# A change to a kernel

A Trainium2 kernel in Tile for eight cores. Each change is traced through the code before it is run; then its result is given, and at the end why.

## The inputs

From the reference program:

~~~python
D_MODEL = 1024
BATCH = 1
SEQ = 256
DEPTH = 2
CHUNK = 64
N_MIXERS = 2
CONV_WIDTH = 31
HGRN_EXPAND = 128
HGRN_HEADS = D_MODEL // HGRN_EXPAND
HEAD_K = HGRN_EXPAND
HEAD_V = D_MODEL // HGRN_HEADS
FFN_DIM = 2816
N_EXPERTS = 8
TOP_K = 2
EXPERT_DIM = 3584
N_EVEN = (DEPTH + 1) // 2
N_ODD = DEPTH // 2
EPS = 1e-6
kernel_name = "hybrid_conformer_hgrn2_moe_trunk"
_drawn_inputs = setup_float32
def setup_float32(seed: int = 0) -> dict:
    key = jax.random.key(0)
    ks = jax.random.split(key, 24)
    d, f32 = D_MODEL, jnp.float32
    def nrm(k, shape, fan_in, scale=1.0):
        return jax.random.normal(k, shape, f32) * (scale * fan_in ** -0.5)
    def gain(k, shape):
        return 1.0 + 0.05 * jax.random.normal(k, shape, f32)
    def bias(k, shape):
        return 0.02 * jax.random.normal(k, shape, f32)
    return {
        "x": jax.random.normal(ks[0], (BATCH, SEQ, d), f32),
        "norm_g": gain(ks[1], (DEPTH, 4, d)),
        "conv_w_in": nrm(ks[2], (N_EVEN, d, 2 * d), d),
        "conv_b_in": bias(ks[3], (N_EVEN, 2 * d)),
        "conv_dw_w": nrm(ks[4], (N_EVEN, CONV_WIDTH, d), CONV_WIDTH),
        "conv_dw_b": bias(ks[5], (N_EVEN, d)),
        "conv_ln_g": gain(ks[6], (N_EVEN, d)),
        "conv_ln_b": bias(ks[7], (N_EVEN, d)),
        "conv_w_out": nrm(ks[8], (N_EVEN, d, d), d),
        "conv_b_out": bias(ks[9], (N_EVEN, d)),
        "hgrn_w_in": nrm(ks[10], (N_ODD, d, 4 * d), d),
        "hgrn_lower_bounds": 0.5 * jax.random.normal(ks[11], (DEPTH, d), f32),
        "hgrn_norm_g": gain(ks[12], (N_ODD, HEAD_V)),
        "hgrn_w_out": nrm(ks[13], (N_ODD, d, d), d),
        "ffn_w_gu": nrm(ks[14], (N_EVEN, d, 2 * FFN_DIM), d),
        "ffn_w_down": nrm(ks[15], (N_EVEN, FFN_DIM, d), FFN_DIM),
        "moe_router": nrm(ks[16], (N_ODD, d, N_EXPERTS), d),
        "moe_w_gu": nrm(ks[17], (N_ODD, N_EXPERTS, d, 2 * EXPERT_DIM), d),
        "moe_w_down": nrm(ks[18], (N_ODD, N_EXPERTS, EXPERT_DIM, d), EXPERT_DIM),
    }
def setup_float32(seed=0):
    import zlib
    import numpy as np
    out = dict(_drawn_inputs(seed))
    spreads = {}
    factors = {}
    for name, (base, spread) in spreads.items():
        noise = np.random.default_rng([zlib.crc32(name.encode()), seed]).standard_normal(out[name].shape)
        drawn = base * np.exp(spread * noise) if base else spread * noise
        out[name] = __import__('jax').numpy.asarray(drawn.astype(out[name].dtype))
    for name, factor in factors.items():
        out[name] = (out[name] * factor).astype(out[name].dtype)
    return out
def setup_inputs():
    return {k: jnp.asarray(v).astype(jnp.bfloat16) for k, v in setup_float32(0).items()}
~~~

## The kernel

This version passes the check below. Parts that the changes do not touch are left out, as marked.

~~~python
import numpy as np
import concourse.bass as bass
from concourse import mybir
ALL = ("core_a", "core_b", "hbm")
BF = mybir.dt.bfloat16
FH = mybir.dt.float16
F32 = mybir.dt.float32
AF = mybir.ActivationFunctionType
OP = mybir.AluOpType
LNEXP = "natural_log_exp_and_others"
SILU = "silu_and_others"
GROUPS = [list(range(8))]
EPS = 1e-6
TAPS = [w for i in range(13) for w in ((i, 18 + i) if i < 13 else ())] + list(range(13, 18))
T = 256
TL = 32
C = 256
def input_shard_spec():
    return {
        "conv_dw_w": (None, None, ALL),
        "conv_dw_b": (None, ALL),
        "hgrn_lower_bounds": (None, ALL),
        "hgrn_w_out": (None, ALL, None),
        "ffn_w_down": (None, ALL, None),
        "moe_w_gu": (None, ALL, None, None),
        "moe_w_down": (None, ALL, None, None),
    }
def decay_sums():
    a, t = np.arange(128)[:, None], np.arange(128)[None, :]
    out = np.zeros((128, 10, 128), np.float32)
    def halves(L):
        mid = t // (2 * L) * (2 * L) + L
        return (a >= mid) & (a <= t), (a < mid) & (a > t)
# ... lines 34 to 42 left out
    return out.astype(np.float16)
def _raw(inst):
    return getattr(inst, "ins", inst)
def kernel(tc, ins, outs):
    nc = tc.nc
    V, S, G, PE, SP = nc.vector, nc.scalar, nc.gpsimd, nc.tensor, nc.sync
    def gate(dma, inst):
        a, b = _raw(dma), _raw(inst)
        tc.add_manual_dep(a, b.name, mybir.DependencyInfo(mybir.DependencyClass.Sync, mybir.DependencyReason.DATA), reason="pace the weight loads")
    def paced(inst, loads):
        for o, a in loads:
            gate(SP.dma_start(out=o, in_=a), inst)
    def bcast(dst, src, kind, pattern):
        with tc.collective(replica_groups=GROUPS, shared_outs=[dst], sems=1) as cc:
            (r,) = cc.sems
            inc = cc.remote_dma_broadcast_einops(dst, src, remote_sem=r, **{kind: pattern})
            cc.wait_inc(r, inc, acquire=[dst])
            return cc.last_trigger
    pid = SP.partition_id()
# ... lines 62 to 66 left out
    ):
        def ps(shape, dt=F32):
            return psp.tile(shape, dt, name="ps", tag="ps")
        identb = per.tile([128, 128], BF, name="identb")
        identh = per.tile([128, 128], FH, name="identh")
        identf = per.tile([128, 128], F32, name="identf")
        onesm = per.tile([128, 128], BF, name="onesm")
        ones1 = per.tile([128, 128], BF, name="ones1")
        onesh = per.tile([128, 128], BF, name="onesh")
        epst = per.tile([128, 1], F32, name="epst")
        iota_c = per.tile([128, C], F32, name="iota_c")
        triu = per.tile([128, 128], BF, name="triu")
# ... lines 79 to 84 left out
        pj = pjp.tile([128, 128], F32, name="pj")
        def fill(n):
            for _ in range(n):
                PE.matmul(pj[:], onesm[:], onesm[:], start=True, stop=True)
        vec = per.tile([128, 128], F32, name="vec")
        hT = per.tile([128, 8, TL], F32, name="hT")
        eid = per.tile([128, 1], F32, name="eid")
        etab = nc.inline_tensor(np.arange(8, dtype=np.float32).reshape(8, 1), name="etab")
        ctab = nc.inline_tensor(decay_sums(), name="ctab")
        def gcol(l, n):
            c = (l * 4 + n) * 8
            return vec[:, c:c + 8].unsqueeze(2).to_broadcast([128, 8, TL])
        def rstd(out, mean_sq, n):
            tmp = (per.tile([128, TL], F32, name="rtmp", tag="rtmp") if n <= TL else big_tmp)
            S.activation(out=tmp[:, 0:n], in_=mean_sq, func=AF.Ln, bias=epst[:])
            return S.activation(out=out, in_=tmp[:, 0:n], func=AF.Exp, scale=-0.5)
        def v3(c):
            return vecb[:, c:c + 8].unsqueeze(2).to_broadcast([128, 8, TL])
        def tok(t, k, j=None):
            a = t[:, k] if j is None else t[:, k, 4 * j:4 * j + 4]
            return a.rearrange("p r t -> p (r t)")
        def flat(ap):
            return ap.rearrange("p a b -> p (a b)")
        gsrc = ins["moe_w_gu"][0, 0].rearrange("(m p) f -> p m f", p=128)
        dsrc = ins["moe_w_down"][0, 0].rearrange("(m p) f -> p m f", p=128)
        def gu_halves(tiles, j):
            return [(t[:, :, h * 512:(h + 1) * 512], gsrc[:, :, h * 3584 + i * 512:h * 3584 + (i + 1) * 512])
                    for i, t in ((j, tiles[j]),) for h in range(2)]
        wgu = [per.tile([128, 8, 1024], BF, name=f"wgu{j}") for j in range(4)]
        first = [l for j in range(4) for l in gu_halves(wgu, j)]
        with tc.sbuf_pool(name="early", bufs=1) as ea:
            wfg = ea.tile([128, 8, 704], BF, name="wfg")
            wfd = ea.tile([128, 3, 1024], BF, name="wfd")
            whi = ea.tile([128, 8, 512], BF, name="whi")
            who = ea.tile([128, 1024], BF, name="who")
            sg = ea.tile([128, T], F32, name="sg")
            hid = ea.tile([128, 3, T], FH, name="hid")
            fs, ee, l1, le, l2, qs, es, sq_, qq, so, os_, og, ro, big_tmp, eq0 = [ea.tile([128, T], F32, name=n) for n in ("fs", "ee", "l1", "le", "l2", "qs", "es", "sg_", "qq", "so", "os", "og", "ro", "bt", "eq0")]
            qd, kd, osq = [ea.tile([128, T], BF, name=n) for n in ("qd", "kd", "osq")]
            gl, lk = [ea.tile([128, 2, 128], FH, name=n) for n in ("gl", "lk")]
            ex = [ea.tile([128, 2, T], FH, name=f"ex{i}") for i in range(2)]
            vv = ea.tile([128, 2, 128], FH, name="vv")
            at = ea.tile([128, 3, 128], FH, name="at")
            on = ea.tile([128, T], FH, name="on")
            qls = {L: ea.tile([128, T // (2 * L), L], FH, name=f"ql{L}") for L in (16, 32, 64, 128)}
            cons = ea.tile([128, 10, 128], FH, name="cons")
            lbrow = ea.tile([128, 128], F32, name="lbrow")
            one = ea.tile([128, 1], F32, name="one")
            lbf = ea.tile([128, 128], F32, name="lbf")
            conv_pool = tc.sbuf_pool(name="conv", bufs=1, side="right")
            cv = conv_pool.__enter__()
            wout = cv.tile([128, 8, 1024], BF, name="wout")
            xt = cv.tile([128, 2, 1024], BF, name="xt")
            rows = cv.tile([128, 128], BF, name="rows")
            xo = cv.tile([TL, 1024], BF, name="xo")
            win = cv.tile([128, 8, 256], BF, name="win")
            diag = cv.tile([128, 31, 128], BF, name="diag")
            rowb = cv.tile([32, 128], BF, name="rowb")
            brow = cv.tile([1, 1024], BF, name="brow")
            V.memset(at[:, 0:2, :], 0.0)
            cmask = ea.tile([128, 128], F32, name="cmask")
            V.memset(rows[96:128, :], 0.0)
            V.memset(rowb[:], 0.0)
            for j in range(2):
                SP.dma_start(out=xt[:, j, :], in_=ins["x"][0, j * 128:(j + 1) * 128, :])
            S.dma_start(out=rows[0:64, :], in_=ins["norm_g"][:].rearrange("l n (m p) -> (l n m) p", p=128))
            S.dma_start(out=rows[64:95, :], in_=ins["conv_dw_w"][0])
            S.dma_start(out=rows[95:96, :], in_=ins["conv_dw_b"][:])
            SP.dma_start(out=rows[96:98, :], in_=ins["conv_b_in"][:].rearrange("o (h c) -> (o h) c", h=2)[:, bass.ds(pid * 128, 128)])
            S.preload_act_table_set(LNEXP)
            for h in (1, 0):
                SP.dma_start(out=win[:, :, h * 128:(h + 1) * 128],
                             in_=ins["conv_w_in"][0].rearrange("(m p) c -> p m c", p=128)[:, :, bass.ds(pid * 128 + h * 1024, 128)])
            SP.dma_start(out=rowb[0:8, :], in_=ins["conv_ln_g"][0].rearrange("(m p) -> m p", p=128))
            SP.dma_start(out=rowb[8:16, :], in_=ins["conv_ln_b"][0].rearrange("(m p) -> m p", p=128))
            SP.dma_start(out=rowb[16:18, :], in_=ins["hgrn_lower_bounds"][:])
            SP.dma_start(out=rowb[18:19, :], in_=ins["hgrn_norm_g"][:])
            SP.dma_start(out=xo[:], in_=ins["x"][0, bass.ds(pid * TL, TL), :])
            SP.dma_start(out=wout[:], in_=ins["conv_w_out"][0].rearrange("(m p) c -> p m c", p=128))
            SP.dma_start(out=brow[:], in_=ins["conv_b_out"][:])
            SP.dma_start(out=eid[:], in_=etab[bass.ds(pid, 1), :].to_broadcast([128, 1]))
            wr = per.tile([128, 8, 8], BF, name="wr")
            SP.dma_start(out=wr[:], in_=ins["moe_router"][0].rearrange("(m p) e -> p m e", p=128))
            SP.dma_start(out=cons[:], in_=ctab[:, :, :])
            ms = cv.tile([128, 2], F32, name="ms")
            rs = cv.tile([128, 2], F32, name="rs")
            junk = cv.tile([128, 1024], BF, name="junk")
            junk2 = cv.tile([128, 1024], BF, name="junk2")
            V.tensor_copy(out=identb[:], in_=identf[:])
            V.tensor_copy(out=identh[:], in_=identf[:])
            fill(22)
            tps = [ps([128, 4, T], BF) for _ in range(2)]
            for j in range(2):
# ... lines 178 to 180 left out
            PE.transpose(pv[:], rows[:], identb[:])
            S.activation(out=junk[:], in_=xt[:, 0, :], func=AF.Square, scale=1.0 / 32.0, accum_out=ms[:, 0:1])
            V.scalar_tensor_tensor(out=junk2[:], in0=xt[:, 1, :], scalar=1.0 / 1024.0, in1=xt[:, 1, :], op0=OP.mult, op1=OP.mult, accum_out=ms[:, 1:2])
            V.tensor_copy(out=vec[:], in_=pv[:])
            xnT = cv.tile([128, 8, T], FH, name="xnT")
            for m in range(0, 8, 2):
                V.tensor_scalar(out=xnT[:, m, :], in0=tps[0][:, m // 2, :], scalar1=vec[:, m:m + 1], scalar2=None, op0=OP.mult)
            for m in range(1, 8, 2):
                S.activation(out=xnT[:, m, :], in_=tps[1][:, m // 2, :], func=AF.Copy, scale=vec[:, m:m + 1])
            rstd(rs[:], ms[:], 2)
            S.preload_act_table_set(SILU)
            rl = cv.tile([128, 2, 128], F32, name="rl")
            rall0 = cv.tile([128, T], F32, name="rall0")
            for j in range(2):
                V.tensor_copy(out=rl[:, j, :], in_=rs[:, j:j + 1].to_broadcast([128, 128]))
            sm = per.tile([128, 8], F32, name="sm")
            vecb = cv.tile([128, 32], F32, name="vecb")
            def tap(e, w):
                e.tensor_scalar(out=diag[:, w, :], in0=identb[:], scalar1=vec[:, 64 + w:65 + w], scalar2=0.5, op0=OP.mult, op1=OP.mult)
            V.tensor_scalar(out=sm[:, 0:1], in0=vec[:, 97:98], scalar1=0.5, scalar2=None, op0=OP.mult)
# ... lines 201 to 214 left out
            th = cv.tile([128, T], F32, name="th")
            av = cv.tile([128, T], F32, name="av")
            upad = cv.tile([128, 30 + T], FH, name="upad")
# ... lines 218 to 229 left out
            V.tensor_tensor(out=sm[:, 1:2], in0=vecb[:, 17:18], in1=vecb[:, 16:17], op=OP.subtract)
            S.activation(out=sm[:, 2:3], in_=sm[:, 1:2], func=AF.Tanh, scale=0.5)
            S.preload_act_table_set(LNEXP)
            V.tensor_scalar(out=sm[:, 3:4], in0=sm[:, 2:3], scalar1=0.5, scalar2=0.5, op0=OP.mult, op1=OP.add)
            V.tensor_scalar(out=sm[:, 4:5], in0=sm[:, 2:3], scalar1=-0.5, scalar2=0.5, op0=OP.mult, op1=OP.add)
# ... lines 235 to 239 left out
            plb = ps([128, 128])
            PE.matmul(plb[:], lbf[:], identf[:], start=True, stop=True)
            S.copy(out=lbrow[:], in_=plb[:])
            yc = cv.tile([128, T], FH, name="yc")
            e0 = V.tensor_scalar(out=yc[:], in0=pc[:], scalar1=vec[:, 95:96], scalar2=None, op0=OP.add)
            paced(e0, [(wfg[:, :, h * 352:(h + 1) * 352], ins["ffn_w_gu"][0].rearrange("(m p) c -> p m c", p=128)[:, :, bass.ds(pid * 352 + h * 2816, 352)]) for h in range(2)]
                  + [(wfd[:, 0:2, :], ins["ffn_w_down"][0, 0:256, :].rearrange("(m p) c -> p m c", p=128)), (wfd[0:96, 2, :], ins["ffn_w_down"][0, 256:352, :])])
            ya = per.tile([128, 8, TL], FH, name="ya")
            bcast(ya[:], yc[:], "rearrange", "R p (S t) -> S p R t")
            G.iota(iota_c[:], pattern=[[1, C]], base=0, channel_multiplier=0, allow_small_or_imprecise_dtypes=True)
            G.memset(triu[:], 1.0)
            G.affine_select(out=triu[:], in_=triu[:], pattern=[[1, 128]], compare_op=OP.is_gt, fill=0.0, base=0, channel_multiplier=-1)
            G.memset(cmask[:], 1.0)
            G.affine_select(out=cmask[:], in_=cmask[:], pattern=[[1, 128]], compare_op=OP.is_ge, fill=0.0, base=0, channel_multiplier=-1)
            px = ps([128, 8, TL], BF)
            for m in range(8):
                PE.transpose(px[:, m, :], xo[:, m * 128:(m + 1) * 128], identb[0:TL, 0:TL])
            V.tensor_copy(out=hT[:], in_=px[:])
            fill(14)
            pm = ps([128, TL])
            for m in range(8):
                PE.matmul(pm[:], onesm[:], ya[:, m, :], start=(m == 0), stop=(m == 7))
            y0 = cv.tile([128, 8, TL], F32, name="y0")
            V.tensor_tensor(out=y0[:], in0=ya[:], in1=pm[:].unsqueeze(1).to_broadcast([128, 8, TL]), op=OP.subtract)
            ysq = cv.tile([128, 8, TL], BF, name="ysq")
            S.activation(out=ysq[:], in_=y0[:], func=AF.Square)
            yg = cv.tile([128, 8, TL], F32, name="yg")
            V.tensor_tensor(out=yg[:], in0=y0[:], in1=v3(0), op=OP.mult)
            fill(14)
            pvv = ps([128, TL])
            for m in range(8):
                PE.matmul(pvv[:], onesm[:], ysq[:, m, :], start=(m == 0), stop=(m == 7))
            rv = cv.tile([128, TL], F32, name="rv")
# ... lines 273 to 276 left out
            z = cv.tile([128, 8, TL], FH, name="z")
# ... lines 278 to 285 left out
            def msq(src, dst_rs, warm=8):
                sq = per.tile([128, 8, TL], BF, name="sq", tag="sq")
                S.activation(out=sq[:], in_=src, func=AF.Square)
                p = ps([128, TL])
                fill(warm)
                for m in range(8):
                    PE.matmul(p[:], onesm[:], sq[:, m, :], start=(m == 0), stop=(m == 7))
                return rstd(dst_rs[:], p[:], TL)
            def b3(r):
                return r[:].unsqueeze(1).to_broadcast([128, 8, TL])
            def residual(u, l, n, out):
                r = per.tile([128, TL], F32, name="rr", tag="rr")
                ug = per.tile([128, 8, TL], F32, name="ug", tag="ug")
                msq(u, r)
                V.tensor_tensor(out=ug[:], in0=u, in1=gcol(l, n), op=OP.mult)
                V.tensor_tensor(out=ug[:], in0=ug[:], in1=b3(r), op=OP.mult)
                gb = lambda a: a.rearrange("p (g b) t -> p g b t", b=2)
                return V.tensor_tensor(out=out, in0=gb(hT[:]), in1=gb(ug[:]), op=OP.add)
            def residual_gather(u, l, n, l2, n2, loads, table=SILU):
                r = per.tile([128, TL], F32, name="rr", tag="rr")
                ug = per.tile([128, 8, TL], F32, name="ug", tag="ug")
                u2 = per.tile([128, 8, TL], F32, name="u2", tag="u2")
                hg = per.tile([128, 8, TL], F32, name="hg", tag="hg")
                hn = per.tile([128, 8, TL], FH, name="hn", tag="hn")
                V.tensor_tensor(out=hg[:], in0=hT[:], in1=gcol(l2, n2), op=OP.mult)
                msq(u, r)
                V.tensor_tensor(out=ug[:], in0=u, in1=gcol(l, n), op=OP.mult)
                V.tensor_tensor(out=u2[:], in0=ug[:], in1=gcol(l2, n2), op=OP.mult)
                V.tensor_tensor(out=u2[:], in0=u2[:], in1=b3(r), op=OP.mult)
                sent = V.tensor_tensor(out=hn[:], in0=hg[:], in1=u2[:], op=OP.add)
                dst = per.tile([128, 8, 8, TL], FH, name="ag", tag="ag")
                r2 = per.tile([128, TL], F32, name="r2", tag="r2")
                rall = per.tile([128, 8, TL], F32, name="rall", tag="rall")
                with tc.collective(replica_groups=GROUPS, shared_outs=[dst[:], rall[:]], sems=2) as cc:
                    i0 = cc.remote_dma_broadcast_einops(dst[:], hn[:], remote_sem=cc.sems[0], repeat="R p m t -> S p m R t")
                    V.tensor_tensor(out=ug[:], in0=ug[:], in1=b3(r), op=OP.mult)
                    V.tensor_tensor(out=hT[:], in0=hT[:], in1=ug[:], op=OP.add)
                    got = msq(hT[:], r2, 20)
                    if table != LNEXP:
                        S.preload_act_table_set(table)
                    i1 = cc.remote_dma_broadcast_einops(rall[:], r2[:], remote_sem=cc.sems[1], repeat="R p t -> S p R t")
                    cc.wait_inc(cc.sems[0], i0, acquire=[dst[:]])
                    cc.wait_inc(cc.sems[1], i1, acquire=[rall[:]])
                paced(got, loads)
                return dst, rall[:].rearrange("p r t -> p (r t)")
            def columns(rall):
                p = ps([128, 2])
                for j in range(2):
                    PE.matmul(p[:, j:j + 1], rall[0:1, j * 128:(j + 1) * 128], identf[0:1, 0:1], start=True, stop=True)
                c = per.tile([128, 2], F32, name="rcol", tag="rcol")
                V.tensor_copy(out=c[:], in_=p[:])
                return c
            def reduce_scatter(nk, lhs, rhs, loads, reg=None):
                part = per.tile([128, 8, T], FH, name="part", tag="part")
                dst = [per.tile([128, 8, 4, TL], FH, name=f"rsd{h}", tag=f"rsd{h}") for h in range(2)]
                with tc.collective(replica_groups=GROUPS, shared_outs=[d[:] for d in dst], sems=2) as cc:
                    inc = []
                    for h in range(2):
                        for q in range(2 * h, 2 * h + 2):
                            p = ps([128, 2, T])
                            for mm in range(2):
                                m = q * 2 + mm
                                for k in range(nk):
                                    if reg is not None and k:
                                        PE.matmul(p[:, mm, :].shape_from_register(reg), lhs(k, m), rhs(k).shape_from_register(reg), start=False, stop=True)
                                    else:
                                        PE.matmul(p[:, mm, :], lhs(k, m), rhs(k), start=(k == 0), stop=(k == nk - 1))
                            if q % 2:
                                last = V.tensor_copy(out=part[:, 2 * q:2 * q + 2, :], in_=p[:])
                            else:
                                S.copy(out=part[:, 2 * q:2 * q + 2, :], in_=p[:])
                        inc.append(cc.remote_dma_broadcast_einops(dst[h][:], part[:, 4 * h:4 * h + 4, :], remote_sem=cc.sems[h], rearrange="R p m (S t) -> S p R m t"))
                    for h in range(2):
                        cc.wait_inc(cc.sems[h], inc[h], acquire=[dst[h][:]])
                paced(last, loads)
                fill(24)
                p = ps([128, 8, TL])
                for h in range(2):
                    for r in range(8):
                        PE.matmul(flat(p[:, 4 * h:4 * h + 4, :]), identh[:], dst[h][:, r].rearrange("p m t -> p (m t)"), start=(r == 0), stop=(r == 7))
                return p
            conv_pool.__exit__(None, None, None)
            hg_loads = ([(whi[:, :, h * 128:(h + 1) * 128], ins["hgrn_w_in"][0].rearrange("(m p) c -> p m c", p=128)[:, :, bass.ds(pid * 128 + h * 1024, 128)]) for h in (0, 1, 3, 2)]
                        + [(who[:], ins["hgrn_w_out"][0])])
            mid_pool = tc.sbuf_pool(name="mid", bufs=1, side="right", reuse_waits="tile")
            mid = mid_pool.__enter__()
            wgu += [mid.tile([128, 8, 1024], BF, name=f"wgu{j}") for j in (4, 5)]
            first += [l for j in (4, 5) for l in gu_halves(wgu, j)]
            u1, rall = residual_gather(po[:], 0, 1, 0, 2, hg_loads + first[0:1])
            fill(16)
            FT = (128, 128, 96)
            up = [ea.tile([128, T], F32, name=f"up{i}") for i in range(2)]
            for j in range(3):
                n = FT[j]
                pg, pu = ps([128, T]), ps([128, T])
                for p, off in ((pg, 0), (pu, 352)):
                    for k in range(8):
                        PE.matmul(p[0:n, :], wfg[:, k, off + j * 128:off + j * 128 + n], tok(u1, k), start=(k == 0), stop=(k == 7))
                V.tensor_tensor(out=sg[0:n, :], in0=pg[0:n, :], in1=rall[0:n, :], op=OP.mult)
                S.activation(out=sg[0:n, :], in_=sg[0:n, :], func=AF.Silu)
                V.tensor_tensor(out=up[j % 2][0:n, :], in0=pu[0:n, :], in1=rall[0:n, :], op=OP.mult)
                V.tensor_tensor(out=hid[0:n, j, :], in0=sg[0:n, :], in1=up[j % 2][0:n, :], op=OP.mult)
            S.preload_act_table_set(LNEXP)
            fill(8)
            u = reduce_scatter(3, lambda k, m: wfd[0:FT[k], k, m * 128:(m + 1) * 128], lambda k: hid[0:FT[k], k, :], first[1:2])
            u2, rall = residual_gather(u[:], 0, 3, 1, 0, first[2:6], LNEXP)
            fill(16)
            pf, pvt = ps([128, 2, 128]), ps([128, 2, 128])
            pq, pog = ps([128, T]), ps([128, T])
            def proj(p, h):
                for k in range(8):
                    PE.matmul(p[:], whi[:, k, h * 128:(h + 1) * 128], tok(u2, k), start=(k == 0), stop=(k == 7))
            def proj_t(p, h):
                for j in range(2):
                    for k in range(8):
                        PE.matmul(p[:, j, :], tok(u2, k, j), whi[:, k, h * 128:(h + 1) * 128], start=(k == 0), stop=(k == 7))
            proj(pq, 0)
            proj_t(pf, 1)
            rcol = columns(rall)
            proj(pog, 3)
            proj_t(pvt, 2)
            f2 = lambda t: t[:].rearrange("p (j k) -> p j k", j=2)
            for j in range(2):
                V.tensor_scalar(out=f2(fs)[:, j, :], in0=pf[:, j, :], scalar1=rcol[:, j:j + 1], scalar2=-10.4, op0=OP.mult, op1=OP.max)
            V.tensor_tensor(out=qs[:], in0=pq[:], in1=rall, op=OP.mult)
            S.activation(out=ee[:], in_=fs[:], func=AF.Exp, scale=-1.0)
            S.activation(out=l1[:], in_=ee[:], func=AF.Ln, bias=one[:])
            V.tensor_tensor(out=f2(le), in0=f2(ee), in1=lbrow[:].unsqueeze(1).to_broadcast([128, 2, 128]), op=OP.mult)
            S.activation(out=l2[:], in_=le[:], func=AF.Ln, bias=one[:])
# ... lines 415 to 421 left out
            pX = [ps([128, 2, T]) for _ in range(3)]
            def sums(p, i, js, kinds, key):
                for j in js:
                    o = p[:, i, j * 128:(j + 1) * 128]
                    PE.matmul(o, gl[:, j, :], cons[:, kinds[j], :], start=True, stop=(key[j] is None))
                    if key[j] is not None:
                        PE.matmul(o, lk[:, j, :], key[j], start=False, stop=True)
# ... lines 429 to 446 left out
            for i, L in enumerate((128, 64, 32, 16)):
                e = ex[i // 2][:, i % 2, :].rearrange("p (s h l) -> p s h l", h=2, l=L)
                V.tensor_tensor(out=qls[L][:], in0=e[:, :, 1, :], in1=qq[:].rearrange("p (s h l) -> p s h l", h=2, l=L)[:, :, 1, :], op=OP.mult)
                for s in range(T // (2 * L)):
                    s0 = 2 * L * s
                    j, o = s0 // 128, s0 % 128
                    dst = pA2[:] if L == 128 else pA[o:o + L, j, o + L:o + 2 * L]
                    PE.matmul(dst, e[:, s, 0, :], qls[L][:, s, :], start=True, stop=True)
            for j in range(2):
                S.activation(out=vv[:, j, :], in_=pvt[:, j, :], func=AF.Copy, scale=rcol[:, j:j + 1])
            S.copy(out=at[:, 2, :], in_=pA2[:])
            for j in range(2):
                V.copy_predicated(out=at[:, j, :], mask=cmask[:].bitcast(mybir.dt.uint32), data=pA[:, j, :])
            V.scalar_tensor_tensor(out=so[:], in0=os_[:], scalar=sm[:, 6:7], in1=so[:], op0=OP.mult, op1=OP.mult)
            pO = ps([128, T])
            PE.matmul(pO[:, 0:128], vv[:, 0, :], at[:, 0, :], start=True, stop=True)
            PE.matmul(pO[:, 128:256], vv[:, 0, :], at[:, 2, :], start=True, stop=False)
            PE.matmul(pO[:, 128:256], vv[:, 1, :], at[:, 1, :], start=False, stop=True)
            S.activation(out=osq[:], in_=pO[:], func=AF.Square)
            V.tensor_tensor(out=og[:], in0=pO[:], in1=so[:], op=OP.mult)
            pR = ps([128, T])
            PE.matmul(pR[:], onesh[:], osq[:], start=True, stop=True)
            rstd(ro[:], pR[:], T)
            V.tensor_tensor(out=on[:], in0=og[:], in1=ro[:], op=OP.mult)
            u = reduce_scatter(1, lambda k, m: who[:, m * 128:(m + 1) * 128], lambda k: on[:], first[6:7])
        with tc.sbuf_pool(name="late", bufs=1, reuse_waits="tile") as la:
            he = la.tile([128, 28, C], BF, name="he")
            xe = la.tile([128, 8, C], BF, name="xe")
            ut = la.tile([128, 2, 1024], FH, name="ut", tag="ut")
            sge = [la.tile([128, 2, C], F32, name=f"sge{i}") for i in range(2)]
            Pm = la.tile([128, 2, C], BF, name="Pm")
            Pg = la.tile([128, 2, C], FH, name="Pg")
            gsel = [la.tile([128, T], FH, name="gsel0"), la.tile([128, T], BF, name="gsel1")]
            wd = [la.tile([128, 4, 1024], BF, name=f"wd{j}") for j in range(5)]
            wgu += [la.tile([128, 8, 1024], BF, name="wgu6")]
            wd = [t[:] for t in wd] + [wgu[0][:, 0:4, :], wgu[0][:, 4:8, :]]
            u3, rall = residual_gather(u[:], 1, 1, 1, 2, first[7:12] + gu_halves(wgu, 6) + [(wd[j], dsrc[:, 4 * j:4 * j + 4, :]) for j in range(5)])
            fill(16)
            pus = [ps([128, 2, C]) for _ in range(2)]
            for i in range(2):
                G.memset(sge[i][:], 0.0)
                V.memset(pus[i][:], 0.0)
            pl = ps([128, 2, 8])
            for j in range(2):
                for k in range(8):
                    PE.matmul(pl[:, j, :], tok(u3, k, j), wr[:, k, :], start=(k == 0), stop=(k == 7))
            lg = la.tile([128, 2, 8], F32, name="lg")
            mx = la.tile([128, 2, 8], F32, name="mx")
            mi = la.tile([128, 2, 8], mybir.dt.uint32, name="mi")
            df = la.tile([128, 2], F32, name="df")
            pw = la.tile([128, 2, 2], F32, name="pw")
            eq = la.tile([128, 2, 2], F32, name="eq")
            mif = la.tile([128, 2, 2], F32, name="mif")
            mk = la.tile([128, 2], F32, name="mk")
            mkb = la.tile([128, 2], BF, name="mkb")
            pos = la.tile([128, 2], F32, name="pos")
            gt = la.tile([128, 2], F32, name="gt")
            ci = la.tile([1, 1], mybir.dt.int32, name="ci")
            cf = la.tile([1, 3], F32, name="cf")
            cw = la.tile([1, 2], mybir.dt.int32, name="cw")
# ... lines 507 to 543 left out
            for q in range(4):
# ... lines 545 to 551 left out
                if q % 2:
                    V.tensor_scalar(out=o, in0=a, scalar1=1.0, scalar2=None, op0=OP.mult)
                else:
                    S.activation(out=o, in_=a, func=AF.Copy)
            V.tensor_scalar(out=pw[:, :, 1], in0=pw[:, :, 0], scalar1=-0.5, scalar2=0.5, op0=OP.mult, op1=OP.add)
            V.tensor_scalar(out=pw[:, :, 0], in0=pw[:, :, 0], scalar1=0.5, scalar2=0.5, op0=OP.mult, op1=OP.add)
# ... lines 558 to 561 left out
            for i, w in enumerate((512.0, 256.0)):
                V.tensor_scalar(out=cf[:, i:i + 1], in0=cf[:, 2:3], scalar1=128.5, scalar2=w, op0=OP.is_gt, op1=OP.mult)
            V.tensor_scalar(out=cw[:], in0=cf[:, 0:2], scalar1=1.0, scalar2=None, op0=OP.max)
            ye = la.tile([128, 2, 1024], BF, name="ye", tag="ut")
            G.memset(ye[:, 1, :], 0.0)
            for j2 in range(14):
                pg, pu = ps([128, 2, C]), pus[j2 % 2]
                for h, p in enumerate((pg, pu)):
                    for i in range(2):
                        j = 2 * j2 + i
                        for k in range(8):
                            PE.matmul(p[:, i, :].shape_from_register(pr[0]), wgu[j // 4][:, k, h * 512 + (j % 4) * 128:h * 512 + (j % 4) * 128 + 128], xe[:, k, :].shape_from_register(pr[0]), start=(k == 0), stop=(k == 7))
                if j2 == 1:
                    for i in (5, 6):
                        SP.dma_start(out=wd[i], in_=dsrc[:, 4 * i:4 * i + 4, :])
                g = sge[j2 % 2]
                S.activation(out=g[:].shape_from_register(er[S][0]), in_=pg[:].shape_from_register(er[S][0]), func=AF.Silu)
                V.tensor_tensor(out=he[:, 2 * j2:2 * j2 + 2, :], in0=g[:], in1=pu[:], op=OP.mult)
            S.preload_act_table_set(LNEXP)
            pt = ps([128, 2, T], FH)
            for c in range(2):
                for j in range(2):
                    PE.transpose(pt[:, c, j * 128:(j + 1) * 128], Pg[:, j, c * 128:(c + 1) * 128], identh[:])
            for c in range(2):
                V.tensor_copy(out=gsel[c][:], in_=pt[:, c, :])
            n_512 = nc.values_load(cw[0:1, 0:1], engines=[PE.engine, S.engine, V.engine], min_val=1, max_val=512, skip_runtime_bounds_check_because="1 or 512")
            n_256 = nc.values_load(cw[0:1, 1:2], engines=[PE.engine], min_val=1, max_val=256, skip_runtime_bounds_check_because="1 or 256")
            for reg, n in zip(pr[1:], (n_512, n_256)):
                PE.move_shape([reg], [[(1, n)]])
            for e in (S, V):
                e.move_shape([er[e][1]], [[(1, n_512)]])
            pY = [[ps([128, 512]) for _ in range(2)] for _ in range(2)]
            for j in range(28):
                for h in range(2):
                    w = wd[j // 4][:, j % 4, h * 512:(h + 1) * 512]
                    PE.matmul(pY[0][h][:], he[:, j, 0:128], w, start=(j == 0), stop=(j == 27))
                    PE.matmul(pY[1][h][:].shape_from_register(pr[1]), he[:, j, 128:256], w.shape_from_register(pr[1]), start=(j == 0), stop=(j == 27))
            for c in range(2):
                f = (lambda ap, e: ap) if c == 0 else (lambda ap, e: ap.shape_from_register(er[e][1]))
                S.activation(out=f(ye[:, c, 0:512], S), in_=f(pY[c][0][:], S), func=AF.Copy)
                V.tensor_scalar(out=f(ye[:, c, 512:1024], V), in0=f(pY[c][1][:], V), scalar1=1.0, scalar2=None, op0=OP.mult)
            u = reduce_scatter(2, lambda k, m: ye[:, k, m * 128:(m + 1) * 128], lambda k: gsel[k][:], [], pr[2])
            hf2 = per.tile([128, 2, TL, 4], F32, name="hf2", tag="hg")
            residual(u[:], 1, 3, hf2[:].rearrange("p b t g -> p g b t"))
            pf2 = ps([128, 2, 128])
            for b in range(2):
                PE.transpose(pf2[:, b, :], hf2[:, b].rearrange("p t g -> p (t g)"), identf[:])
            fo = la.tile([128, 256], BF, name="fo")
            V.tensor_copy(out=fo[:], in_=pf2[:].rearrange("p b c -> p (b c)"))
            fin = per.tile([128, 8, 256], BF, name="fin", tag="ag")
            bcast(fin[:], fo[:], "repeat", "R p f -> S p R f")
            SP.dma_start(out=outs[0][0].flatten().rearrange("(r p f) -> p r f", r=8, p=128), in_=fin[:])
        mid_pool.__exit__(None, None, None)
~~~

## The check

Each version is built for the chip and then run in the instruction-level simulator with its race detector on. The run must end, and the outputs must be finite and agree with the reference within bounds. A version can fail by a data race, a semaphore race, a deadlock, NaN or inf, wrong values, a read of memory that it has not written, or a refusal by the build. The simulator fills memory that was never written with NaN and refuses most reads of bytes that still belong to an earlier tile. Tile gives a tile its slot at its first write; tiles of one tag take their slots in the order in which the code first writes them, while other ready work may be reordered; a deadlock over slots is found when the kernel is built.

## Change 1, to the kernel above

~~~diff
--- before.py
+++ after.py
@@ -108,8 +108,8 @@
         gsrc = ins["moe_w_gu"][0, 0].rearrange("(m p) f -> p m f", p=128)
         dsrc = ins["moe_w_down"][0, 0].rearrange("(m p) f -> p m f", p=128)
         def gu_halves(tiles, j):
-            return [(t[:, :, h * 512:(h + 1) * 512], gsrc[:, :, h * 3584 + i * 512:h * 3584 + (i + 1) * 512])
-                    for i, t in ((j, tiles[j]),) for h in range(2)]
+            return [(tiles[j][:, k:k + 4, h * 512:(h + 1) * 512], gsrc[:, k:k + 4, h * 3584 + j * 512:h * 3584 + (j + 1) * 512])
+                    for h in range(2) for k in (0, 4)]
         wgu = [per.tile([128, 8, 1024], BF, name=f"wgu{j}") for j in range(4)]
         first = [l for j in range(4) for l in gu_halves(wgu, j)]
         with tc.sbuf_pool(name="early", bufs=1) as ea:
@@ -166,6 +166,7 @@
             wr = per.tile([128, 8, 8], BF, name="wr")
             SP.dma_start(out=wr[:], in_=ins["moe_router"][0].rearrange("(m p) e -> p m e", p=128))
             SP.dma_start(out=cons[:], in_=ctab[:, :, :])
+            SP.dma_start(out=first[0][0], in_=first[0][1])
             ms = cv.tile([128, 2], F32, name="ms")
             rs = cv.tile([128, 2], F32, name="rs")
             junk = cv.tile([128, 1024], BF, name="junk")
@@ -243,7 +244,7 @@
             yc = cv.tile([128, T], FH, name="yc")
             e0 = V.tensor_scalar(out=yc[:], in0=pc[:], scalar1=vec[:, 95:96], scalar2=None, op0=OP.add)
             paced(e0, [(wfg[:, :, h * 352:(h + 1) * 352], ins["ffn_w_gu"][0].rearrange("(m p) c -> p m c", p=128)[:, :, bass.ds(pid * 352 + h * 2816, 352)]) for h in range(2)]
-                  + [(wfd[:, 0:2, :], ins["ffn_w_down"][0, 0:256, :].rearrange("(m p) c -> p m c", p=128)), (wfd[0:96, 2, :], ins["ffn_w_down"][0, 256:352, :])])
+                  + [(wfd[:, 0:2, :], ins["ffn_w_down"][0, 0:256, :].rearrange("(m p) c -> p m c", p=128)), (wfd[0:96, 2, :], ins["ffn_w_down"][0, 256:352, :])] + first[1:3])
             ya = per.tile([128, 8, TL], FH, name="ya")
             bcast(ya[:], yc[:], "rearrange", "R p (S t) -> S p R t")
             G.iota(iota_c[:], pattern=[[1, C]], base=0, channel_multiplier=0, allow_small_or_imprecise_dtypes=True)
@@ -335,7 +336,7 @@
                 c = per.tile([128, 2], F32, name="rcol", tag="rcol")
                 V.tensor_copy(out=c[:], in_=p[:])
                 return c
-            def reduce_scatter(nk, lhs, rhs, loads, reg=None):
+            def reduce_scatter(nk, lhs, rhs, loads):
                 part = per.tile([128, 8, T], FH, name="part", tag="part")
                 dst = [per.tile([128, 8, 4, TL], FH, name=f"rsd{h}", tag=f"rsd{h}") for h in range(2)]
                 with tc.collective(replica_groups=GROUPS, shared_outs=[d[:] for d in dst], sems=2) as cc:
@@ -346,10 +347,7 @@
                             for mm in range(2):
                                 m = q * 2 + mm
                                 for k in range(nk):
-                                    if reg is not None and k:
-                                        PE.matmul(p[:, mm, :].shape_from_register(reg), lhs(k, m), rhs(k).shape_from_register(reg), start=False, stop=True)
-                                    else:
-                                        PE.matmul(p[:, mm, :], lhs(k, m), rhs(k), start=(k == 0), stop=(k == nk - 1))
+                                    PE.matmul(p[:, mm, :], lhs(k, m), rhs(k), start=(k == 0), stop=(k == nk - 1))
                             if q % 2:
                                 last = V.tensor_copy(out=part[:, 2 * q:2 * q + 2, :], in_=p[:])
                             else:
@@ -359,6 +357,8 @@
                         cc.wait_inc(cc.sems[h], inc[h], acquire=[dst[h][:]])
                 paced(last, loads)
                 fill(24)
+                return gathered_sum(dst)
+            def gathered_sum(dst):
                 p = ps([128, 8, TL])
                 for h in range(2):
                     for r in range(8):
@@ -371,7 +371,7 @@
             mid = mid_pool.__enter__()
             wgu += [mid.tile([128, 8, 1024], BF, name=f"wgu{j}") for j in (4, 5)]
             first += [l for j in (4, 5) for l in gu_halves(wgu, j)]
-            u1, rall = residual_gather(po[:], 0, 1, 0, 2, hg_loads + first[0:1])
+            u1, rall = residual_gather(po[:], 0, 1, 0, 2, hg_loads + first[3:5])
             fill(16)
             FT = (128, 128, 96)
             up = [ea.tile([128, T], F32, name=f"up{i}") for i in range(2)]
@@ -387,8 +387,8 @@
                 V.tensor_tensor(out=hid[0:n, j, :], in0=sg[0:n, :], in1=up[j % 2][0:n, :], op=OP.mult)
             S.preload_act_table_set(LNEXP)
             fill(8)
-            u = reduce_scatter(3, lambda k, m: wfd[0:FT[k], k, m * 128:(m + 1) * 128], lambda k: hid[0:FT[k], k, :], first[1:2])
-            u2, rall = residual_gather(u[:], 0, 3, 1, 0, first[2:6], LNEXP)
+            u = reduce_scatter(3, lambda k, m: wfd[0:FT[k], k, m * 128:(m + 1) * 128], lambda k: hid[0:FT[k], k, :], first[5:7])
+            u2, rall = residual_gather(u[:], 0, 3, 1, 0, first[7:15], LNEXP)
             fill(16)
             pf, pvt = ps([128, 2, 128]), ps([128, 2, 128])
             pq, pog = ps([128, T]), ps([128, T])
@@ -468,7 +468,7 @@
             PE.matmul(pR[:], onesh[:], osq[:], start=True, stop=True)
             rstd(ro[:], pR[:], T)
             V.tensor_tensor(out=on[:], in0=og[:], in1=ro[:], op=OP.mult)
-            u = reduce_scatter(1, lambda k, m: who[:, m * 128:(m + 1) * 128], lambda k: on[:], first[6:7])
+            u = reduce_scatter(1, lambda k, m: who[:, m * 128:(m + 1) * 128], lambda k: on[:], first[15:17])
         with tc.sbuf_pool(name="late", bufs=1, reuse_waits="tile") as la:
             he = la.tile([128, 28, C], BF, name="he")
             xe = la.tile([128, 8, C], BF, name="xe")
@@ -480,7 +480,9 @@
             wd = [la.tile([128, 4, 1024], BF, name=f"wd{j}") for j in range(5)]
             wgu += [la.tile([128, 8, 1024], BF, name="wgu6")]
             wd = [t[:] for t in wd] + [wgu[0][:, 0:4, :], wgu[0][:, 4:8, :]]
-            u3, rall = residual_gather(u[:], 1, 1, 1, 2, first[7:12] + gu_halves(wgu, 6) + [(wd[j], dsrc[:, 4 * j:4 * j + 4, :]) for j in range(5)])
+            def wd_half(j, h):
+                return wd[j][:, :, h * 512:(h + 1) * 512], dsrc[:, 4 * j:4 * j + 4, h * 512:(h + 1) * 512]
+            u3, rall = residual_gather(u[:], 1, 1, 1, 2, first[17:24] + gu_halves(wgu, 6) + [wd_half(j, 0) for j in range(5)])
             fill(16)
             pus = [ps([128, 2, C]) for _ in range(2)]
             for i in range(2):
@@ -572,8 +574,8 @@
                         for k in range(8):
                             PE.matmul(p[:, i, :].shape_from_register(pr[0]), wgu[j // 4][:, k, h * 512 + (j % 4) * 128:h * 512 + (j % 4) * 128 + 128], xe[:, k, :].shape_from_register(pr[0]), start=(k == 0), stop=(k == 7))
                 if j2 == 1:
-                    for i in (5, 6):
-                        SP.dma_start(out=wd[i], in_=dsrc[:, 4 * i:4 * i + 4, :])
+                    for o, a in [wd_half(i, 0) for i in (5, 6)] + [wd_half(i, 1) for i in range(7)]:
+                        SP.dma_start(out=o, in_=a)
                 g = sge[j2 % 2]
                 S.activation(out=g[:].shape_from_register(er[S][0]), in_=pg[:].shape_from_register(er[S][0]), func=AF.Silu)
                 V.tensor_tensor(out=he[:, 2 * j2:2 * j2 + 2, :], in0=g[:], in1=pu[:], op=OP.mult)
@@ -584,23 +586,48 @@
                     PE.transpose(pt[:, c, j * 128:(j + 1) * 128], Pg[:, j, c * 128:(c + 1) * 128], identh[:])
             for c in range(2):
                 V.tensor_copy(out=gsel[c][:], in_=pt[:, c, :])
-            n_512 = nc.values_load(cw[0:1, 0:1], engines=[PE.engine, S.engine, V.engine], min_val=1, max_val=512, skip_runtime_bounds_check_because="1 or 512")
+            n_512 = nc.values_load(cw[0:1, 0:1], engines=[PE.engine, S.engine], min_val=1, max_val=512, skip_runtime_bounds_check_because="1 or 512")
             n_256 = nc.values_load(cw[0:1, 1:2], engines=[PE.engine], min_val=1, max_val=256, skip_runtime_bounds_check_because="1 or 256")
             for reg, n in zip(pr[1:], (n_512, n_256)):
                 PE.move_shape([reg], [[(1, n)]])
-            for e in (S, V):
-                e.move_shape([er[e][1]], [[(1, n_512)]])
+            S.move_shape([er[S][1]], [[(1, n_512)]])
             pY = [[ps([128, 512]) for _ in range(2)] for _ in range(2)]
-            for j in range(28):
-                for h in range(2):
+            part = per.tile([128, 8, T], FH, name="part", tag="part")
+            dst = [per.tile([128, 8, 4, TL], FH, name=f"rsd{h}", tag=f"rsd{h}") for h in range(2)]
+            def down(h, js):
+                for j in js:
                     w = wd[j // 4][:, j % 4, h * 512:(h + 1) * 512]
                     PE.matmul(pY[0][h][:], he[:, j, 0:128], w, start=(j == 0), stop=(j == 27))
                     PE.matmul(pY[1][h][:].shape_from_register(pr[1]), he[:, j, 128:256], w.shape_from_register(pr[1]), start=(j == 0), stop=(j == 27))
-            for c in range(2):
-                f = (lambda ap, e: ap) if c == 0 else (lambda ap, e: ap.shape_from_register(er[e][1]))
-                S.activation(out=f(ye[:, c, 0:512], S), in_=f(pY[c][0][:], S), func=AF.Copy)
-                V.tensor_scalar(out=f(ye[:, c, 512:1024], V), in0=f(pY[c][1][:], V), scalar1=1.0, scalar2=None, op0=OP.mult)
-            u = reduce_scatter(2, lambda k, m: ye[:, k, m * 128:(m + 1) * 128], lambda k: gsel[k][:], [], pr[2])
+            def spread(h):
+                o = h * 512
+                S.activation(out=ye[:, 0, o:o + 256], in_=pY[0][h][:, 0:256], func=AF.Copy)
+                V.tensor_copy(out=ye[:, 0, o + 256:o + 512], in_=pY[0][h][:, 256:512])
+                S.activation(out=ye[:, 1, o:o + 512].shape_from_register(er[S][1]), in_=pY[1][h][:].shape_from_register(er[S][1]), func=AF.Copy)
+            def combine(h):
+                for q in range(2 * h, 2 * h + 2):
+                    p = ps([128, 2, T])
+                    for mm in range(2):
+                        m = q * 2 + mm
+                        PE.matmul(p[:, mm, :], ye[:, 0, m * 128:(m + 1) * 128], gsel[0][:], start=True, stop=False)
+                        PE.matmul(p[:, mm, :].shape_from_register(pr[2]), ye[:, 1, m * 128:(m + 1) * 128], gsel[1][:].shape_from_register(pr[2]), start=False, stop=True)
+                    if q % 2:
+                        V.tensor_copy(out=part[:, 2 * q:2 * q + 2, :], in_=p[:])
+                    else:
+                        S.copy(out=part[:, 2 * q:2 * q + 2, :], in_=p[:])
+                return cc.remote_dma_broadcast_einops(dst[h][:], part[:, 4 * h:4 * h + 4, :], remote_sem=cc.sems[h], rearrange="R p m (S t) -> S p R m t")
+            with tc.collective(replica_groups=GROUPS, shared_outs=[d[:] for d in dst], sems=2) as cc:
+                down(0, range(28))
+                spread(0)
+                down(1, range(6))
+                inc = [combine(0)]
+                down(1, range(6, 28))
+                spread(1)
+                inc.append(combine(1))
+                for h in range(2):
+                    cc.wait_inc(cc.sems[h], inc[h], acquire=[dst[h][:]])
+            fill(24)
+            u = gathered_sum(dst)
             hf2 = per.tile([128, 2, TL, 4], F32, name="hf2", tag="hg")
             residual(u[:], 1, 3, hf2[:].rearrange("p b t g -> p g b t"))
             pf2 = ps([128, 2, 128])
~~~

### Trace

1. Hunks in order.
 - `gu_halves` now gives four pieces per tile, `k` in (0, 4) for each `h`.
 - `first[0]` is issued on SP ungated after `cons`.
 - `first[1:3]` joins the loads gated on `e0`.
 - `reduce_scatter` loses `reg`, and its summing tail becomes `gathered_sum(dst)`.
 - The slices of `first` handed to each stage are renumbered.
 - The `wd` loads become column halves via `wd_half`; nine of them are issued at `j2 == 1`.
 - `n_512` is no longer loaded for V, and V's `move_shape` is gone.
 - The down projection, the copies to `ye`, the combine and the last reduce-scatter are rewritten as `down`, `spread` and `combine` inside one collective. They touch tags `part`, `rsd0`, `rsd1` and `ps`, and two semaphores.

2. Weight pieces. For j=0 they are columns 0:512 with m 0:4 and 4:8, then columns 512:1024 (source 3584:4096) with m 0:4 and 4:8. Together they cover [8, 1024]. For j=6 the sources are 3072:3584 and 6656:7168, and 7168 is exactly 2*3584. Both sides of each DMA are [128, 4, 512].

3. Does every piece still get loaded once? Tiles 0 to 3 give `first[0..15]` and tiles 4 and 5 give 16..23, so there are 24. The uses are 0; 1:3; 3:5; 5:7; 7:15; 15:17; 17:24. They join without gap or repeat, and `gu_halves(wgu, 6)` adds the last four.

4. Is a piece used before its tile exists? `first[0..4]` lie in `wgu[0]` and `wgu[1]`, made from `per` before `early` opens. Index 16, the first piece of `wgu[4]` in `mid`, is now loaded in the third `reduce_scatter` rather than the next gather. `mid` was entered before the first `residual_gather`, and `first` was extended at the same place. The conv bytes beneath belong to a pool already closed; the third reduce-scatter's `last` depends through the data on `po` and all later layers, and Tile's tile-wise reuse waits cover the earlier occupants.

5. Can a gated load block SP so that its own gate never fires? `paced(e0, ...)` follows the x and `win` loads on SP, which `e0` needs. The larger list is gated on that V instruction. Pieces 15:17 wait on `last`, whose inputs (`who`, `whi`) were queued earlier. No waiter stands ahead of its producer.

6. `wd` halves. `wd_half(j, h)` takes columns h*512 to h*512+512, and the source rows 4j to 4j+4 end at 28 for j=6. The gather loads h=0 for j 0..4; the nine loads at `j2 == 1` are (5,0), (6,0) and (0..6, 1). That makes 14 halves, all present.

7. Are `wd[5]` and `wd[6]` written over live data? They alias `wgu[0]`, read for j=0..3, that is `j2` 0 and 1. The DMAs are traced after the inner loops of `j2 == 1`, so each is a write after those reads and Tile makes it wait. No matmul from `j2 == 2` on touches `wgu[0]`, since j//4 is at least 1. `down` reads them later as traced read-after-write dependencies. Half 1 of `wd[0..4]` has no earlier reader, and its tile already holds its slot through half 0.

8. `down`. Each of `pY[c][h]` is [128, 512] F32, 2048 bytes, one bank. For h=0: j=0 has start, j=14 neither flag, j=27 stop. For h=1 the group is split 0..5 and 6..27, with `combine(0)` between. Does a start in `combine(0)` clear the open group's bits? The Trainium skill limits that clearing to the bank written and its quadrants. `p` is a different live tile, and two live tiles never share a bank, so j=6 still adds onto j=5.

9. Inside `combine`, `p` is [128, 2, 256] F32, one bank holding two groups. mm=0 runs start then add, and is finished before mm=1 starts. The latter's clearing affects bits only, not data, so the sum for mm=0 stays. The second matmul uses `pr[2]`, 1 or 256 columns, on columns that the full first matmul wrote.

10. Slots of tag `ps`. The first-write order is `pY[0][0]`, `pY[1][0]`, `pY[0][1]`, `pY[1][1]`, then two `p`, then two more. The pool's size lies in left-out lines. Could a `p` wait for an h=1 accumulator that PE finishes only later? At `combine(0)` the h=0 tiles have their last reader in `spread(0)`, already ahead on S and V and needing nothing from `combine`. At most two `p` and two open `pY` are needed together. The passing code already has `pY`'s four live at once, and freed h=0 banks could serve the two `p`. No cycle over slots appears.

11. `spread`. S reads `pY[0][h]` columns 0:256 and V reads 256:512, the same bank from two engines, and the Trainium skill says even two reads there collide. Is anything ordering them? Both access one tensor, and Tile's bank tracking serializes any pair of two engines on one bank within a tensor. The reads run one after the other, and PE is by then in other banks.

12. Contents of `ye`. Plane 0 is written as 0:256, 256:512, then 512:768, 768:1024, before each matching `combine`. Plane 1 is zeroed by `G.memset` beforehand, and S overwrites 1 or 512 columns per half. In the 1-column case `pY[1][h]` holds only column 0, and S reads only column 0. `combine(0)` takes m=0..3, columns 0:512; `combine(1)` takes 512:1024. Reads and writes are disjoint between halves.

13. Registers. V no longer reads `pY[1][1]` by register: S handles both halves with `er[S][1]`, moved before use. `pr[1]` and `pr[2]` are still set on PE. No `er[V][1]` use remains after the hunk. `er[V][0]` is not in the rewritten part.

14. Names. `combine` reads `cc`, `part` and `dst` from the enclosing kernel at call time. `dst` was last a matmul destination in the loop over L, but is reassigned to the two `rsd` tiles before any call. `gathered_sum` takes its own argument and is defined before the first `reduce_scatter` call.

15. Collective. Each half is sent once on its own semaphore, after its two `part` quarters, and `wait_inc` matches `inc[0]` and `inc[1]` to `sems[0]` and `sems[1]`. Entering earlier does not release `rsd0` early: the tile must still wait for the previous tile of its tag, read in the third sum. Engine work within a collective already occurs in `residual_gather`. All cores issue the same order, so no peer wait is reversed. The removed `paced(last, [])` gated nothing.

16. Weighing. The riskiest new access is S and V reading one bank of `pY[0][h]`, closed by same-bank tracking. Next is the h=1 accumulation held open across `combine(0)`, closed by separate banks. Space does not grow: the tags and tiles are reused. No fault was found; the remaining doubt is in unprinted pool sizes. The forecast is that the version passes.

Verdict before the run: it passes the check (chance of passing: 88 in 100).

### Result

The version passed the check.

## Why change 1 passed

A near version read memory that it had not written, or went out of bounds:

~~~text
concourse.bass_interp.WorkerFailure: Worker process crashed during simulation: 1 (exit code 1), 2 (exit code 1), 3 (exit code 1), 4 (exit code 1), 5 (exit code 1), 6 (exit code 1), 7 (exit code 1), 8 (exit code 1)
Worker 1 raised RuntimeError: Attempt to read data for psum tensor ps_1977 (id: 77) accessed memory that's potentially conflicting with
- ps_1842 (line 69, id: 71)
(The other workers' errors are in this exception's `raised`, and on stderr.)
~~~

From that version to this one:

~~~diff
--- before.py
+++ after.py
@@ -587,10 +587,9 @@
             for c in range(2):
                 V.tensor_copy(out=gsel[c][:], in_=pt[:, c, :])
-            n_512 = nc.values_load(cw[0:1, 0:1], engines=[PE.engine], min_val=1, max_val=512, skip_runtime_bounds_check_because="1 or 512")
-            n_256 = nc.values_load(cw[0:1, 1:2], engines=[PE.engine, S.engine, V.engine], min_val=1, max_val=256, skip_runtime_bounds_check_because="1 or 256")
+            n_512 = nc.values_load(cw[0:1, 0:1], engines=[PE.engine, S.engine], min_val=1, max_val=512, skip_runtime_bounds_check_because="1 or 512")
+            n_256 = nc.values_load(cw[0:1, 1:2], engines=[PE.engine], min_val=1, max_val=256, skip_runtime_bounds_check_because="1 or 256")
             for reg, n in zip(pr[1:], (n_512, n_256)):
                 PE.move_shape([reg], [[(1, n)]])
-            for e in (S, V):
-                e.move_shape([er[e][1]], [[(1, n_256)]])
+            S.move_shape([er[S][1]], [[(1, n_512)]])
             pY = [[ps([128, 512]) for _ in range(2)] for _ in range(2)]
             part = per.tile([128, 8, T], FH, name="part", tag="part")
@@ -602,9 +601,8 @@
                     PE.matmul(pY[1][h][:].shape_from_register(pr[1]), he[:, j, 128:256], w.shape_from_register(pr[1]), start=(j == 0), stop=(j == 27))
             def spread(h):
-                for c in range(2):
-                    f = (lambda ap, e: ap) if c == 0 else (lambda ap, e: ap.shape_from_register(er[e][1]))
-                    o = h * 512
-                    S.activation(out=f(ye[:, c, o:o + 256], S), in_=f(pY[c][h][:, 0:256], S), func=AF.Copy)
-                    V.tensor_scalar(out=f(ye[:, c, o + 256:o + 512], V), in0=f(pY[c][h][:, 256:512], V), scalar1=1.0, scalar2=None, op0=OP.mult)
+                o = h * 512
+                S.activation(out=ye[:, 0, o:o + 256], in_=pY[0][h][:, 0:256], func=AF.Copy)
+                V.tensor_copy(out=ye[:, 0, o + 256:o + 512], in_=pY[0][h][:, 256:512])
+                S.activation(out=ye[:, 1, o:o + 512].shape_from_register(er[S][1]), in_=pY[1][h][:].shape_from_register(er[S][1]), func=AF.Copy)
             def combine(h):
                 for q in range(2 * h, 2 * h + 2):
~~~

The place most easily broken is `pY[1][h]`, the rows of `he[:, j, 128:256]`. `down` writes it with `pY[1][h][:].shape_from_register(pr[1])`, and `pr[1]` holds `n_512`: 512 columns when `cf[:, 2:3]` exceeds 128.5, otherwise 1. In the 1 case PE writes column 0 only, and the rest of the bank still belongs to an earlier `ps` tile.

The line that keeps it right is `S.activation(out=ye[:, 1, o:o + 512].shape_from_register(er[S][1]), in_=pY[1][h][:].shape_from_register(er[S][1]), func=AF.Copy)`. It starts at column 0, and `er[S][1]` is set from the same `n_512`, so the read is exactly as wide as the write.

The near version gave S and V `n_256` and cut the tile in two. V's read began at `pY[c][h][:, 256:512]`. With both counts at 1 it read column 256, which this tile had never written. The message, a read of PSUM tile `ps_1977` conflicting with `ps_1842`, does not identify the instruction. Among the lines that differ, this is the only PSUM read that can reach columns its tile never wrote, and with it gone the version passes. With 512 and 256 the two cut reads would have covered written columns (no run shown isolates that case).

The deciding rule, that most reads of bytes still belonging to an earlier tile are refused, comes from the check and the message. The first kernel was protected because S and V each read a whole `pY[1][h]` from column 0 with `n_512`.

On a chip. No chip run of this version is shown, and a pass in the simulator leaves that open.

The trace in hindsight. The forecast was right. Step 12 decided it: `pY[1][h]` holds only column 0 in the 1 case and S reads only column 0; step 13 adds that V no longer reads by register. Step 16 ranked the shared bank of `pY[0][h]` highest, while the near run failed on an unwritten column.

Two steps are false. Step 4, "now loaded in the third `reduce_scatter`": `first[15:17]` goes to the second, since `reduce_scatter` is called for `wfd` and `who` only. Step 15, "read in the third sum": the earlier `rsd` tiles are read in the second sum; the third reads the new ones.

Step 10 rested on the unprinted pool size. The pass settles the slot doubt for the build.

To carry over. When a PSUM tile is written with a register-held width and its evacuation is split between engines, take the smallest register value and check that every piece still starts and ends inside the columns written.
